# A change to a kernel

A Trainium2 kernel in raw Bass. Each change is traced through the code before it is run; then its result is given, and at the end why.

## The inputs

From the reference program:

~~~python
D_MODEL = 1024
BATCH = 1
SEQ = 512
DEPTH = 2
N_MIXERS = 2
S5_GROUP = 16
S5_GROUPS = D_MODEL // S5_GROUP
S5_STATE = 64
N_HEADS = 16
HEAD_DIM = D_MODEL // N_HEADS
IDX_HEADS = 8
IDX_DIM = 64
TOPK_MAX = 256
Q_BLOCK = 128
ROPE_THETA = 10000.0
D_FF = ((8 * D_MODEL // 3 + 255) // 256) * 256
N_S5 = (DEPTH + 1) // 2
N_DSA = DEPTH // 2
DSA_PROJ = 3 * D_MODEL + IDX_HEADS * IDX_DIM + IDX_DIM + IDX_HEADS
EPS = 1e-6
DEPTH_2 = 1
HEAD_DIM_2 = 64
MEM_LEN = 256
NORM_EPS = 1e-6
NEG = -1e30
SCALE = HEAD_DIM_2 ** -0.5
A_HEADS = 4
A_CONFIGS = ((128, 1), (512, 4), (2048, 16))
B_HEADS = 4
SB_BLOCK = 128
C_HEADS = 4
C_KV_HEADS = 2
C_WINDOW = 128
D_HEADS = 4
MOBA_BLOCK = 256
MOBA_TOPK = 3
MOBA_QCHUNK = 16
BAND_BLOCK = 128
REL_BUCKETS = 32
REL_MAX_DIST = 2048
A_BIAS_LO = 0
C_BIAS_LO = A_HEADS
D_BIAS_LO = A_HEADS + C_HEADS
REL_HEADS = A_HEADS + C_HEADS + D_HEADS
X_HEADS = 4
X_HEAD_DIM = 64
X_W = X_HEADS * X_HEAD_DIM
X_SCALE = X_HEAD_DIM ** -0.5
def setup_inputs(seed=0):
    out = dict(first_inputs(seed))
    for name, value in second_inputs(seed + 1).items():
        if name != "x":
            out[name + "_2"] = value
    return out
def setup_inputs(seed=0):
    import zlib
    import numpy as np
    out = dict(_drawn_inputs(seed))
    spreads = {}
    factors = {'s5_lambda_re': 8.0,
     'dsa_q_norm': 8.0,
     'dsa_k_norm': 8.0,
     'g_mix_2': 3.471,
     'g_group_2': 4.552,
     'sinks_2': 8.0,
     'g_cross_2': 8.0,
     'g_mem_2': 8.0,
     'g_mlp_2': 4.118,
     'g_final_2': 2.745}
    for name, (base, spread) in spreads.items():
        noise = np.random.default_rng([zlib.crc32(name.encode()), seed]).standard_normal(out[name].shape)
        drawn = base * np.exp(spread * noise) if base else spread * noise
        out[name] = jnp.asarray(drawn.astype(out[name].dtype))
    for name, factor in factors.items():
        out[name] = (out[name] * factor).astype(out[name].dtype)
    return out
~~~

## The kernel

This version passes the check below. Parts that the changes do not touch are left out, as marked.

~~~python
from contextlib import ExitStack
import numpy as np
import concourse.bass as bass
from concourse import mybir
F32 = mybir.dt.float32
F32R = mybir.dt.float32r
I32 = mybir.dt.int32
ALU = mybir.AluOpType
ACT = mybir.ActivationFunctionType
AX = mybir.AxisListType
P = 128
S = 512
D = 1024
TB = S // P
KT = D // P
EPS = 1e-6
NEG = -1e30
G, GH, GP = 64, 16, 64
CH = P // GH
NC = S // CH
# ... lines 21 to 23 left out
HD = 64
# ... lines 25 to 28 left out
DSA_W = 3 * D + NI * HD + HD + NI
# ... lines 30 to 38 left out
SLOT = 2048
GAINS = ["norm_mix0", "norm_mix1", "norm_ffn0", "norm_ffn1", "g_mix", "g_cross", "g_mem", "g_mlp", "g_group"]
def shape_constants():
    f = np.float32
    row, col = np.arange(P)[:, None], np.arange(P)[None, :]
    masks = np.stack([np.where(col <= row, 0, NEG), col >= row, col < row], 1).astype(f)
    inv = f(10000.0) ** (-np.arange(0, HD, 2, dtype=f) / f(HD))
    ang = np.arange(S, dtype=f)[:, None] * inv[None, :]
    cos, sin = np.cos(ang).astype(f), np.sin(ang).astype(f)
    rope = np.stack([np.concatenate([cos, cos], 1), np.concatenate([-sin, sin], 1)])
    rope = np.ascontiguousarray(rope.reshape(2, TB, P, HD).transpose(2, 0, 1, 3))
    dist = np.arange(BIAS_W) - (P - 1)
    n = np.maximum(dist, 0)
    big = 16 + (np.log(np.maximum(n, 1).astype(f) / f(16)) / f(np.log(128.0)) * f(16)).astype(np.int32)
    bucket = np.where(n < 16, n, np.minimum(big, BUCKETS - 1))
    times = np.where(dist >= 0, (n <= 128).astype(int) + (n % 4 == 0) + (n % 16 == 0), 0)
    basis = np.zeros((BUCKETS + 3, BIAS_W), f)
    basis[bucket, np.arange(BIAS_W)] = 1
    basis[BUCKETS] = np.where(times > 0, np.log(np.maximum(times, 1)), NEG)
    basis[BUCKETS + 1] = np.where((dist >= 0) & (dist < 128), 0, NEG)
    basis[BUCKETS + 2] = np.where(dist >= 0, 0, NEG)
    pick = np.zeros((3, NREL), f)
    pick[np.arange(NREL) // 4, np.arange(NREL)] = 1
    sign = np.where(np.arange(P) < GP, 1, -1).astype(f)[:, None]
    return {
        "c_ident": np.eye(P, dtype=f), "c_masks": masks, "c_rope": rope, "c_basis": basis, "c_pick": pick,
        "c_sign": sign,
    }
GLU_SLOT, GLU_SLOTS = 0, 8
FFN_SLOT = [8, 61]
FFN_DOWN = [4, 4, 4, 4, 4, 2]
DSA_SLOT = 42
WO_SLOT = 57
HIN_SLOT = 95
MEM_SLOT = 107
HOUT_SLOT = 109
XQ_SLOT = 113
XO_SLOT = 114
MLP_SLOT = [115, 131]
SLOTS = 147
FFN_TILE, HIN_TILE, MEM_TILE, XQ_TILE, MLP_TILE = [0, 22], 44, 52, 53, [54, 62]
GLU_PANEL, FFN_PANEL, DSA_PANEL, WO_PANEL, HIN_PANEL = 0, [4, 16], 6, 14, 18
MEM_PANEL, HOUT_PANEL, XO_PANEL, MLP_PANEL = 20, 21, 23, [25, 27]
FFN_HID, MLP_HID = [0, 22], [44, 52]
def program(nc, w, out):
    with ExitStack() as ctx:
        def sem(name):
            return ctx.enter_context(nc.semaphore(name))
        def fixed(name, shape, dt=F32):
            return ctx.enter_context(nc.sbuf_tensor(name, shape, dt))
        x_res = fixed("x_res", [P, TB, D])
        xT_hi = fixed("xT_hi", [P, KT, S], F32R)
        xT_lo = fixed("xT_lo", [P, KT, S], F32R)
        raw = fixed("raw", [P, 2, SLOT])
        w_hi = fixed("w_hi", [P, 2, SLOT], F32R)
        w_lo = fixed("w_lo", [P, 2, SLOT], F32R)
        arena = fixed("arena", [P, 2 * FT * S])
        spare = fixed("spare", [P, 3072])
        ident = fixed("ident", [P, P])
        masks = fixed("masks", [P, 3, P])
        sign = fixed("sign", [P, 1])
        gain_rows = fixed("gain_rows", [len(GAINS) * KT, P])
# ... lines 101 to 106 stand in the diff
        rstd = fixed("rstd", [P, 64])
        r8 = fixed("r8", [P, G])
        neg_max = fixed("neg_max", [P, 4])
        row_sum = fixed("row_sum", [P, 4])
        inv_sum = fixed("inv_sum", [P, 4])
        sinks = fixed("sinks", [P, 4])
        sinks_neg = fixed("sinks_neg", [P, 4])
        rope = fixed("rope", [P, 2, TB, HD])
        rope_q = fixed("rope_q", [P, 2, TB, HD])
        rope_k = fixed("rope_k", [P, 2, TB, HD])
        gain_qk = fixed("gain_qk", [P, 2, HD])
        head_ss = fixed("head_ss", [P, 3, 8])
        head_rs = fixed("head_rs", [P, 3, 8])
        w_idx = fixed("w_idx", [P, TB, NI])
        top = fixed("top", [P, 8])
        above = fixed("above", [P, 1])
        sink_e = fixed("sink_e", [P, 4])
        PS = ctx.enter_context(nc.psum_tensor("PS", [P, 8, 512], F32))
        KB = 1024
        region_at = {n: nc.lookup_mloc(t).addr for n, t in (
            ("arena", arena), ("spare", spare), ("x_hi", xT_hi), ("x_lo", xT_lo), ("w_hi", w_hi), ("w_lo", w_lo), ("raw", raw),
            ("x_res", x_res), ("rope_q", rope_q), ("rope_k", rope_k))}
        def place(name, where, at, shape, dt=F32):
            return nc.alloc_sbuf_tensor_at(name, shape, dt, offset=region_at[where] + at)
        u = place("u", "arena", 0, [NC, G, CH, GH])
        y = place("y", "arena", 0, [NC, NB, CH, P])
        xp = place("xp", "arena", 32 * KB, [NC, CH, D])
        tab_c = place("tab_c", "arena", 32 * KB, [P, G, NC])
        tab_s = place("tab_s", "arena", 48 * KB, [P, G, NC])
        b_n = place("b_n", "arena", 64 * KB, [P, G, GH])
        b_s = place("b_s", "arena", 68 * KB, [P, G, GH])
        c_n = place("c_n", "arena", 72 * KB, [P, G, GH])
        c_s = place("c_s", "arena", 76 * KB, [P, G, GH])
        decay = place("decay", "arena", 80 * KB, [P, GB, NC])
        tmp_b = place("tmp_b", "arena", 82 * KB, [P, GB, CH, GH])
        pw_r = place("pw_r", "spare", 0, [P, G, CH + 1])
        pw_i = place("pw_i", "spare", 2304, [P, G, CH + 1])
        pw_rs = place("pw_rs", "spare", 4608, [P, G, CH + 1])
        pw_is = place("pw_is", "spare", 6912, [P, G, CH + 1])
        uT = place("uT", "x_hi", 0, [P, G, NC])
        nat_b = place("nat_b", "x_lo", 0, [G, 3, GP, GH])
        nat_c = place("nat_c", "x_hi", 0, [P, NB, 3, GP])
        nat_l = place("nat_l", "x_lo", 12 * KB, [G, 2, 2, GP])
        out_a = [place("out_a0", "x_lo", 0, [P, GB, CH + 1, GH]), place("out_a1", "x_res", 8704, [P, GB, CH + 1, GH]),
                 place("out_a2", "raw", 8 * KB, [P, GB, CH + 1, GH])]
        out_b = place("out_b", "w_lo", 12 * KB, [P, GB, CH, GH])
        in_w = place("in_w", "x_lo", 4608, [P, GB, CH, GH])
        small = place("small", "w_hi", 0, [P, 32, G])
        in_t = place("in_t", "w_hi", 0, [P, GB, 2, GP])
        in_s = place("in_s", "w_hi", 4 * KB, [P, GB, 2, GP])
        taps = place("taps", "w_hi", 8 * KB, [P, GB, CH, GH])
        lag = place("lag", "w_hi", 12 * KB, [GH, GB, CH, GH])
        bar = place("bar", "w_lo", 0, [P, 2, G, GH])
        prod1 = place("prod1", "w_lo", 0, [P, G, NC // 4])
        prod2 = place("prod2", "w_lo", 4 * KB, [P, G, NC // 4])
        part1 = place("part1", "w_lo", 0, [P, GB, NC // 2])
        part2 = place("part2", "w_lo", 4 * KB, [P, GB, NC // 2])
        spin_p = place("spin_p", "spare", 9216, [P, 6, G])
        half_p = [place("half_p0", "x_lo", 8704, [P, (G - GB * POOL_TABLES) * NC // 4]), place("half_p1", "x_lo", 12 * KB, [P, (G - GB * POOL_TABLES) * NC // 4])]
        spin = place("spin", "rope_q", 0, [P, 6, G])
        v1 = place("v1", "w_lo", 0, [P, GB, NC])
        v2 = place("v2", "w_lo", 2 * KB, [P, GB, NC])
# ... lines 169 to 193 left out
        ki_raw = place("ki_raw", "spare", 0, [P, TB, HD + NI])
        relu_i = place("relu_i", "spare", 2 * KB, [P, 2, 512])
        ki_n = place("ki_n", "spare", 8 * KB, [P, TB, HD])
        ki_c = place("ki_c", "spare", 1152, [P, TB, HD])
        ki_st = place("ki_st", "spare", 9 * KB, [P, TB, 3, HD])
# ... lines 199 to 234 left out
        ld_x, ld_lam, ld_par, ld_rows, ld_const, ld_late, ld_res, stored = (
            sem("ld_x"), sem("ld_lam"), sem("ld_par"), sem("ld_rows"), sem("ld_const"), sem("ld_late"), sem("ld_res"), sem("stored"))
# ... lines 237 to 241 left out
        s5_par, s5_outa, s5_outb, s5_inw, s5_dec, s5_skip = sem("s5_par"), sem("s5_outa"), sem("s5_outb"), sem("s5_inw"), sem("s5_dec"), sem("s5_skip")
        s5_step, s5_spin, s5_tab, s5_half = sem("s5_step"), sem("s5_spin"), sem("s5_tab"), sem("s5_half")
        s5_lag, s5_lag_sb, s5_taps, s5_zero = sem("s5_lag"), sem("s5_lag_sb"), sem("s5_taps"), sem("s5_zero")
        s5_int, s5_int_sb, s5_v, s5_rot, s5_cz, s5_y, s5_gelu = (
            sem("s5_int"), sem("s5_int_sb"), sem("s5_v"), sem("s5_rot"), sem("s5_cz"), sem("s5_y"), sem("s5_gelu"))
        x_final = sem("x_final")
        ld_qk, qk_tables = sem("ld_qk"), sem("qk_tables")
        head_sq_done, head_sum, head_rstd, head_norm, head_sin, head_cos, head_done = (
            sem("head_sq_done"), sem("head_sum"), sem("head_rstd"), sem("head_norm"), sem("head_sin"), sem("head_cos"), sem("head_done"))
        head_t, head_t_sb = sem("head_t"), sem("head_t_sb")
        ki_squared = sem("ki_squared")
        ki_sq, ki_rs, ki_done, ki_t, ki_t_sb = sem("ki_sq"), sem("ki_rs"), sem("ki_done"), sem("ki_t"), sem("ki_t_sb")
        idx_dot, idx_relu, idx_sum, idx_chosen = sem("idx_dot"), sem("idx_relu"), sem("idx_sum"), sem("idx_chosen")
        q_padded, at_dot, at_logit, at_max, at_prob, at_turn, at_turn_sb, at_pv, at_inv, at_out = (
            sem("q_padded"), sem("at_dot"), sem("at_logit"), sem("at_max"), sem("at_prob"), sem("at_turn"),
            sem("at_turn_sb"), sem("at_pv"), sem("at_inv"), sem("at_out"))
        ld_bias, bias_row, bias_row_sb, bias_out, ld_bias_t = (
            sem("ld_bias"), sem("bias_row"), sem("bias_row_sb"), sem("bias_out"), sem("ld_bias_t"))
        grp_sq, grp_rstd, grp_norm = sem("grp_sq"), sem("grp_rstd"), sem("grp_norm")
        ld_mem, mem_sq, mem_rstd, mem_norm, ld_last = sem("ld_mem"), sem("mem_sq"), sem("mem_rstd"), sem("mem_norm"), sem("ld_last")
        gains_t, gains_sb = sem("gains_t"), sem("gains_sb")
        block = ctx.enter_context(nc.Block())
        def f32(ap):
            return ap.bitcast(F32)
        dsa_units = []
        for b in range(TB):
            for h in range(NH):
                mask = masks[:, 0, :] if b == 0 else chosen[:, BLK[b]:BLK[b] + P * (b + 1)]
                dsa_units.append((qT[:, h // 2, P * b:P * b + P], kT[:, h // 2, 0:P * (b + 1)], mask,
                                  [v_dsa[:, k, P * (h // 2):P * (h // 2) + P] for k in range(b + 1)], h % 2,
                                  o_nat[:, b, HD * h:HD * h + HD], None))
        def hybrid_units(group):
            q_at, k_at, rel, v, v_at = {"a": (0, 2, 0, v_ab, 0), "b": (4, 6, None, v_ab, 256),
                                        "c": (8, 10, 4, v_cd, 0), "d": (12, 14, 8, v_cd, 128)}[group]
            units = []
            for b in range(TB):
                for h in range(4):
                    first = max(0, b - 1) if group == "c" else 0
                    k_tile = (0, 1, 1, 0)[h] if group == "c" else h // 2
                    v_head = h // 2 if group == "c" else h
                    v_cols = slice(v_at + P * (v_head // 2), v_at + P * (v_head // 2) + P)
                    o_at = 256 * "abcd".index(group) + HD * h
                    units.append((hqk[:, q_at + h // 2, P * b:P * b + P],
                                  hqk[:, k_at + k_tile, P * first:P * (b + 1)],
                                  None if rel is None else bias[:, rel + h, 0:P * (b + 1 - first)][:, ::-1],
                                  [v[:, k, v_cols] for k in range(first, b + 1)], v_head % 2,
                                  o_nat[:, b, o_at:o_at + HD], h if group == "c" else None))
            return units
        soft_units = hybrid_units("a") + hybrid_units("c") + hybrid_units("d")
        stick_units = hybrid_units("b")
        mem_units = [(qxT[:, h // 2, P * b:P * b + P], kxT[:, h // 2, :], None,
                      [vx[:, m, P * (h // 2):P * (h // 2) + P] for m in range(2)], h % 2,
                      ox[:, b, HD * h:HD * h + HD], None)
                     for b in range(TB) for h in range(4)]
        DSA_UNIT, SOFT_UNIT, STICK_UNIT, MEM_UNIT = 0, 64, 112, 128
        def head_copied(e):
            return TB * (DSA_PANEL + 1 + (e >= TB)) + e + 1
        @block.sync
        def _(sp):
            for j, name in ((0, "s5_lambda_re"), (1, "s5_lambda_im")):
                for half in range(2):
                    sp.dma_start(nat_l[:, j, half, :], w[name][0]).then_inc(ld_lam, 16)
# ... lines 304 to 309 stand in the diff
            sp.dma_start(skip[:, :, :].rearrange("p g h -> p (g h)"), w["s5_d"][0:1, :].broadcast_to([GH, D])).then_inc(ld_rows, 16)
            def slot_free(g):
                sp.wait_ge(w_split, g - 1)
            def put(par, dst, src):
                sp.dma_start(dst, src).then_inc(w_raw[par], 16)
            def load_pair(par, a, b, n):
                v = raw[:, par, 0:KT * 2 * n].rearrange("p (k t n) -> p k t n", t=2, n=n)
                put(par, v[:, :, 0, :], a)
                put(par, v[:, :, 1, :], b)
            def load_rows(par, src, n):
                m = src.shape[1]
                v = raw[:, par, 0:m * n].rearrange("p (k n) -> p k n", n=n)
                put(par, v[:, 0:m // 2, :], src[:, 0:m // 2, :])
                put(par, v[:, m // 2:m, :], src[:, m // 2:m, :])
            def tiles(ap):
                return ap.rearrange("(k p) n -> p k n", p=P)
            glu = tiles(w["s5_w_glu"][0])
            for j in range(4):
                for k in range(0, KT, 4):
                    g = GLU_SLOT + 2 * j + k // 4
                    if g >= 2:
                        slot_free(g)
                    v = raw[:, g % 2, :].rearrange("p (k t n) -> p k t n", t=2, n=256)
                    put(g % 2, v[:, :, 0, :], glu[:, k:k + 4, 256 * j:256 * j + 256])
                    put(g % 2, v[:, :, 1, :], glu[:, k:k + 4, D + 256 * j:D + 256 * j + 256])
                    if g == 0:
                        sp.wait_ge(s5_zero, 1)
                        for b in range(NB):
                            sp.wait_ge(s5_lag_sb, b + 1)
                            if b >= 1:
                                sp.wait_ge(s5_y, b)
                            for s in range(CH):
                                sp.dma_start(taps[GH * s:GH * s + GH, :, s:CH, :].rearrange("p g t h -> p g (t h)"),
                                             lag[:, :, 0:CH - s, :].rearrange("p g t h -> p g (t h)")).then_inc(s5_taps, 16)
                if j == 0:
                    sp.wait_ge(s5_gelu, NB)
                    sp.dma_start(x_res[:, :, :], w["x"].rearrange("(b p) d -> p b d", p=P)).then_inc(ld_res, 16)
            def ffn_loads(layer):
                up = tiles(w["ffn_w_gate_up"][layer])
                down = tiles(w["ffn_w_down"][layer])
                g0 = FFN_SLOT[layer]
                with sp.Fori(0, FT // 2) as i:
                    for j in range(2):
                        slot_free(i * 2 + (g0 + j))
                        v = raw[:, (g0 + j) % 2, :].rearrange("p (k t n) -> p k t n", t=2, n=P)
                        put((g0 + j) % 2, v[:, :, 0, :], up[:, :, bass.ds(i * (2 * P) + j * P, P)])
                        put((g0 + j) % 2, v[:, :, 1, :], up[:, :, bass.ds(i * (2 * P) + (FF + j * P), P)])
                g0 += FT
                with sp.Fori(0, 2) as i:
                    k = 0
                    for j, m in enumerate(FFN_DOWN):
                        slot_free(i * len(FFN_DOWN) + (g0 + j))
                        load_rows((g0 + j) % 2, down[:, k:k + m, bass.ds(i * 512, 512)], 512)
                        k += m
            ffn_loads(0)
            def panel_loads(g0, src, n, kt=KT):
                for k in range(0, kt, 4):
                    slot_free(g0 + k // 4)
                    load_rows((g0 + k // 4) % 2, src[:, k:k + 4, :], n)
            w_in = tiles(w["dsa_w_in"][0])
            panel_loads(DSA_SLOT, w_in[:, :, 3 * D:3 * D + 512], 512)
# ... lines 371 to 377 left out
            sp.wait_ge(hid_done, FFN_HID[1] + FT + 2)
            sp.dma_start(basis[:, :], w["c_basis"]).then_inc(ld_bias, 16)
            sp.dma_start(table[0:BUCKETS, :], w["rel_table_2"]).then_inc(ld_bias, 16)
            sp.dma_start(table[BUCKETS:BUCKETS + 3, :], w["c_pick"]).then_inc(ld_bias, 16)
# ... lines 382 to 387 left out
            for j, c in enumerate((768, 1024, 1536)):
# ... lines 389 to 394 left out
            for j, c in enumerate((2048, 2304)):
# ... lines 396 to 413 left out
            sp.wait_ge(w_used, HIN_SLOT + 12)
            sp.dma_start(mem[:, :, :], w["mem_2"].rearrange("(b p) d -> p b d", p=P)).then_inc(ld_mem, 16)
# ... lines 416 to 421 left out
            sp.dma_start(g_last[:, :], w["g_final_2"].rearrange("(a d) -> a d", a=1).broadcast_to([P, D])).then_inc(ld_last, 16)
            up, down = tiles(w["w_up_2"][0]), tiles(w["w_down_2"][0])
            for part in range(MLP_PARTS):
                g0 = MLP_SLOT[part]
                with sp.Fori(0, MT // 4) as i:
# ... lines 427 to 432 left out
                with sp.Fori(0, 2) as i:
# ... lines 434 to 437 left out
            for tb in range(TB):
                sp.wait_ge(x_final, tb + 1)
                sp.dma_start(out[P * tb:P * tb + P, :], x_out[:, tb, :]).then_inc(stored, 16)
            sp.wait_ge(stored, 16 * TB)
        @block.gpsimd
        def _(pool):
# ... lines 444 to 452 left out
            pool.wait_ge(ld_const, 16 * 2)
            for half in range(2):
                link(pool.tensor_scalar(half_mask[:, half:half + 1], sign[:, :], 1.0 - 2 * half, 0.0, ALU.mult, ALU.max))
# ... lines 456 to 461 left out
            pool.tensor_tensor(skip[:, :, :], skip[:, :, :], ident[0:GH, 0:GH].unsqueeze(1).broadcast_to([GH, G, GH]), ALU.mult).then_inc(s5_skip, 1)
# ... lines 463 to 466 left out
            q_re, q_im = (small[:, i, :].unsqueeze(2).broadcast_to([P, G, GH]) for i in (15, 16))
# ... lines 468 to 474 left out
            def output_rest(b):
                gs = slice(GB * b, GB * b + GB)
                cn = c_n[:, gs, :].unsqueeze(2).broadcast_to([P, GB, CH, GH])
                cs = c_s[:, gs, :].unsqueeze(2).broadcast_to([P, GB, CH, GH])
                pr = pw_r[:, gs, 1:CH + 1].unsqueeze(3).broadcast_to([P, GB, CH, GH])
                pi = pw_is[:, gs, 1:CH + 1].unsqueeze(3).broadcast_to([P, GB, CH, GH])
# ... lines 481 to 486 left out
            def rotated(o_r, o_i, x_r, x_i, y_r, y_i, groups, n):
                y_r, y_i = (y.unsqueeze(2).broadcast_to([P, groups, n]) for y in (y_r, y_i))
# ... lines 489 to 559 left out
            def head_rsqrt(n):
# ... lines 561 to 563 left out
                rsqrt(head_rs[:, n % 2, :], head_ss[:, n % 2, :], 8, 1.0 / HD).then_inc(head_rstd, 1)
            def head_cosine(e, table, tb):
# ... lines 566 to 571 left out
                pool.tensor_tensor(head_c[:, e % 2, :].rearrange("p (h d) -> p h d", d=HD),
                                   head_n[:, e % 3, :].rearrange("p (h d) -> p h d", d=HD),
                                   table[:, 0, tb, :].unsqueeze(1).broadcast_to([P, 8, HD]), ALU.mult).then_inc(head_cos, 1)
            pool.wait_ge(qk_tables, 1)
            split_run(DSA_SLOT + 2, 1)
            for tb in range(TB):
                if tb == TB - 1:
                    split_run(DSA_SLOT + 3, 1)
                head_cosine(tb, rope, tb)
            split_run(DSA_SLOT + 4, 1)
            pool.wait_ge(ki_sq, 1)
            rsqrt(head_rs[:, 2, 0:TB], head_ss[:, 2, 0:TB], TB, 1.0 / HD).then_inc(ki_rs, 1)
# ... lines 584 to 594 left out
            split_run(DSA_SLOT + 13, 2)
            def invert_sum(units, u0, e):
                c, sink = slice(e % 4, e % 4 + 1), units[e][6]
                pool.wait_ge(at_prob, u0 + e + 1)
                if e >= 4:
                    pool.wait_ge(at_out, u0 + e - 3)
                if sink is not None:
                    link(pool.tensor_tensor(row_sum[:, c], row_sum[:, c], sink_e[:, c], ALU.add))
                pool.tensor_tensor(inv_sum[:, c], row_sum[:, c], minus_one[:, 0:1], ALU.pow).then_inc(at_inv, 1)
            def pad_queries(units, u0, first=0, last=None, soft=True):
                n = len(units)
                for t in range(first, n if last is None else last):
                    if soft and t >= 4:
                        invert_sum(units, u0, t - 4)
                    if u0 + t >= 4:
                        pool.wait_ge(at_dot, u0 + t - 3)
                    pool.tensor_tensor(q_pad[:, (u0 + t) % 4, :], units[t][0], half_mask[:, t % 2:t % 2 + 1].broadcast_to([P, P]),
                                       ALU.mult).then_inc(q_padded, 1)
                if soft and last is None:
                    for e in range(n - 4, n):
                        invert_sum(units, u0, e)
            pool.wait_ge(head_done, 5 * TB)
            pool.wait_ge(head_t_sb, 20)
            pad_queries(dsa_units, DSA_UNIT, 0, 4)
            split_run(WO_SLOT, 1)
            pad_queries(dsa_units, DSA_UNIT, 4, 44)
            split_run(WO_SLOT + 1, 1)
            pad_queries(dsa_units, DSA_UNIT, 44)
            split_run(WO_SLOT + 2, 3)
            norm_rstd(2)
            split_run(WO_SLOT + 5, 1)
            ffn_split(1)
            split_run(HIN_SLOT + 2, 10)
            pool.wait_ge(t_free, HIN_TILE + 10)
            pad_queries(soft_units, SOFT_UNIT, 0, 4)
            split_run(MEM_SLOT, 1)
            pad_queries(soft_units, SOFT_UNIT, 4, 14)
            split_run(MEM_SLOT + 1, 1)
            pad_queries(soft_units, SOFT_UNIT, 14)
            pad_queries(stick_units, STICK_UNIT, 0, 10, soft=False)
            pool.wait_ge(mem_sq, 2)
            rsqrt(rstd[:, 32:34], ssq[:, 32:34], 2, 1.0 / D).then_inc(mem_rstd, 1)
            pad_queries(stick_units, STICK_UNIT, 10, soft=False)
            pool.wait_ge(grp_sq, 4 * TB)
            rsqrt(rstd[:, 16:32], ssq[:, 16:32], 16, 1.0 / 256).then_inc(grp_rstd, 1)
            split_run(MEM_SLOT + 2, 2)
            split_run(HOUT_SLOT + 2, 3)
            norm_rstd(4)
            split_run(HOUT_SLOT + 5, 1)
            pool.wait_ge(t_free, XQ_TILE + 3)
            pad_queries(mem_units, MEM_UNIT)
            split_run(XQ_SLOT + 2, 1)
            norm_rstd(5)
            split_run(XO_SLOT + 2, 1)
            for part in range(MLP_PARTS):
                g0 = MLP_SLOT[part] + 2
                with pool.Fori(0, MT // 4) as i:
                    for j in range(2):
                        split_rest(i * 2 + (g0 + j), (g0 + j) % 2)
                split_run(g0 + MT // 2, MT // 2)
            norm_rstd(6)
        @block.scalar
# ... lines 657 to 663 stand in the diff
                n = w[name].shape[0] * KT
                act.dma_start(gain_rows[row:row + n, :], w[name].rearrange("a (k p) -> (a k) p", p=P)).then_inc(ld_late, 16)
                row += n
            act.dma_start(rope[:, :, :, :], w["c_rope"]).then_inc(ld_qk, 16)
            for j, name in enumerate(("dsa_q_norm", "dsa_k_norm")):
                act.dma_start(gain_qk[:, j, :], w[name][0:1, :].broadcast_to([P, HD])).then_inc(ld_qk, 16)
            act.dma_start(sinks[:, :], w["sinks_2"][0:1, :].broadcast_to([P, 4])).then_inc(ld_qk, 16)
            steps = [0]
            def link(ins):
                ins.then_inc(a_step, 1)
                steps[0] += 1
                act.wait_ge(a_step, steps[0])
            def square(first, last):
                act.wait_ge(ld_x, 16)
                for s in range(first, last):
                    if s >= 1:
                        act.wait_ge(s5_sq, s)
                    act.activation(junk[:, :], xp[:, s, :], ACT.Square, accum_out=ssq[0:NC, s:s + 1]).then_inc(s5_sq, 1)
            act.wait_ge(s5_nat, 1)
            act.activation(small[:, 1:3, :].rearrange("p a g -> p (a g)"), PS[:, 0, 0:2 * G], ACT.Copy).then_inc(s5_nat_sb, 1)
            act.wait_ge(s5_nat, 2)
            act.activation(b_n[:, :, :].rearrange("p g h -> p h g"),
                           PS[:, 1:3, :].rearrange("p b (h g) -> p (b h) g", g=G), ACT.Copy).then_inc(s5_nat_sb, 1)
            act.wait_ge(s5_nat, 3)
            act.activation(b_s[:, :, :].rearrange("p g h -> p h g"),
                           PS[:, 3:5, :].rearrange("p b (h g) -> p (b h) g", g=G), ACT.Copy).then_inc(s5_nat_sb, 1)
            square(0, 3)
            act.wait_ge(s5_ang, 1)
            act.activation(small[:, 12, :], small[:, 11, :], ACT.Sin).then_inc(s5_sin, 1)
            act.activation(small[:, 13, :], small[:, 11, :], ACT.Sin, scale=0.5).then_inc(s5_sin, 1)
            square(3, CH)
            act.wait_ge(s5_nat, 4)
            act.activation(c_n[:, :, :].rearrange("p g h -> p (g h)"), PS[:, 5:7, :].rearrange("p b n -> p (b n)"), ACT.Copy).then_inc(s5_nat_sb, 1)
            act.wait_ge(s5_nat, 5)
            act.activation(c_s[:, 0:G // 2, :].rearrange("p g h -> p (g h)"), PS[:, 7, :], ACT.Copy).then_inc(s5_nat_sb, 1)
            act.wait_ge(s5_nat, 6)
            act.activation(c_s[:, G // 2:G, :].rearrange("p g h -> p (g h)"), PS[:, 1, :], ACT.Copy).then_inc(s5_nat_sb, 1)
            act.wait_ge(gains_t, 1)
            act.activation(gains[:, :], PS[:, 0, 0:len(GAINS) * KT], ACT.Copy).then_inc(gains_sb, 1)
            act.wait_ge(s5_rstd, 1)
            for s in range(CH):
                act.activation(u[:, :, s, :], xp[:, s, :].rearrange("p (g h) -> p g h", h=GH), ACT.Copy,
                               scale=rstd[0:NC, s:s + 1]).then_inc(s5_u, 1)
            def gelu(b):
                act.wait_ge(s5_y, b + 1)
                act.activation(y[:, b, :, :].rearrange("p t (g h) -> p g t h", h=GH),
                               PS[0:NC, 6:8, :].rearrange("p b (g t h) -> p (b g) t h", t=CH, h=GH), ACT.Gelu_apprx_tanh).then_inc(s5_gelu, 1)
            def decay_out(b):
                if b >= 1:
                    act.wait_ge(s5_cz, b)
                act.activation(decay[:, :, 1:NC], r8[:, GB * b:GB * b + GB].unsqueeze(2).broadcast_to([P, GB, NC - 1]), ACT.Copy).then_inc(s5_dec, 1)
            def maps_out(b):
                act.wait_ge(s5_int, b + 1)
                if b >= 1:
                    act.wait_ge(s5_v, b)
                pt = PS[:, 2:4, :].rearrange("p b (g r q) -> p (b g) r q", r=2, q=GP)
                act.activation(in_t[:, :, :, :], pt, ACT.Copy)
                act.activation(in_s[:, :, 0, :], pt[:, :, 1, :], ACT.Copy)
                act.activation(in_s[:, :, 1, :], pt[:, :, 0, :], ACT.Copy, scale=-1.0).then_inc(s5_int_sb, 1)
                act.wait_ge(s5_lag, b + 1)
                if b >= 1:
                    act.wait_ge(s5_taps, 16 * CH * b)
                act.activation(lag[:, :, :, :].rearrange("p g t h -> p (g t h)"),
                               PS[0:GH, 0:2, :].rearrange("p b n -> p (b n)"), ACT.Copy).then_inc(s5_lag_sb, 1)
            act.wait_ge(s5_spin, 1)
            maps_out(0)
            for q in range(8):
                act.wait_ge(s5_ut, q + 1)
                act.activation(uT[:, GB * q:GB * q + GB, :].rearrange("p g c -> p (g c)"), PS[:, q, :], ACT.Copy).then_inc(s5_ut_sb, 1)
            decay_out(0)
            for b in range(1, NB):
                maps_out(b)
                decay_out(b)
                gelu(b - 1)
            def turn_hi(j0, n, gain=None, width=S, dst=xT_hi, view=None, banks=4, k0=0):
                for k in range(k0, n):
                    act.wait_ge(turned, j0 + k + 1)
                    o, i = dst[:, k, 0:width], PS[:, k % banks, 0:width]
                    if view:
                        o, i = view(o, i)
                    act.activation(o, i, ACT.Copy, scale=1.0 if gain is None else gains[:, gain * KT + k:gain * KT + k + 1]).then_inc(x_hi_done, 1)
            def round_slot(g, par, use):
                act.wait_ge(w_raw[par], use * 32)
                if not isinstance(g, int) or g >= 2:
                    act.wait_ge(w_used, g - 1)
                act.activation(w_hi[:, par, :], raw[:, par, :], ACT.Copy).then_inc(w_rounded, 1)
# ... lines 750 to 802 left out
            def head_turned(pi, dst, at):
                for j in range(4):
                    act.wait_ge(head_t, 4 * pi + j + 1)
                    act.activation(dst[:, at + j, :], PS[:, j, :], ACT.Copy).then_inc(head_t_sb, 1)
            g = DSA_SLOT
            round_run(g + 2, 1)
            for tb in range(TB):
# ... lines 810 to 814 left out
                act.activation(head_n[:, tb % 3, :], PS[:, 4 + tb, :], ACT.Copy).then_inc(n_free, 1)
            round_run(g + 4, 1)
            act.wait_ge(w_used, g + 3)
            act.activation(ki_raw[:, :, :], PS[:, 4:8, 0:HD + NI], ACT.Copy).then_inc(n_free, TB)
            act.wait_ge(n_free, TB * (DSA_PANEL + 3))
            act.activation(ki_c[:, :, :], ki_raw[:, :, 0:HD], ACT.Square).then_inc(ki_squared, 1)
            for j in range(4):
                round_run(g + 5 + 2 * j, 1)
                for tb in range(TB):
# ... lines 824 to 831 left out
                    act.activation(head_n[:, e % 3, :], PS[:, 4 + tb, :], ACT.Copy).then_inc(n_free, 1)
                if j == 0:
                    head_turned(0, qiT, 0)
                    for head in range(2):
                        act.wait_ge(ki_t, head + 1)
                        act.activation(kiT[head][:, :], PS[:, head, :], ACT.Copy).then_inc(ki_t_sb, 1)
                    for e in range(3 * NI):
# ... lines 839 to 842 left out
                        act.activation(relu_i[:, e % 2, 0:n], PS[:, e % 4, 0:n], ACT.Relu, scale=HD ** -0.5).then_inc(idx_relu, 1)
                else:
                    head_turned(j, qT if j < 3 else kT, (0, 0, 4, 0)[j])
            for j in range(2):
                round_run(g + 13 + 2 * j, 1)
                for tb in range(TB):
# ... lines 849 to 851 left out
                    act.activation(v_dsa[:, tb, 512 * j:512 * j + 512], PS[:, 4 + tb, :], ACT.Copy).then_inc(n_free, 1)
                if j == 0:
                    head_turned(4, kT, 4)
            def attend_act(units, u0, stick=False, late_slot=(None, 0)):
                n = len(units)
                for t in range(n + 3):
                    if t == late_slot[0]:
                        round_run(late_slot[1], 1)
                    if stick and t < n:
                        cols = units[t][1].shape[1]
# ... lines 862 to 873 left out
                    if 0 <= e < n:
                        cols = units[e][1].shape[1]
# ... lines 876 to 878 left out
                        act.activation(probT[:, e % 2, 0:cols], PS[:, 3 + e % 2, 0:cols], ACT.Copy).then_inc(at_turn_sb, 1)
                    if not stick and t < n:
                        cols, sink = units[t][1].shape[1], units[t][6]
# ... lines 882 to 884 left out
                        if sink is not None:
                            act.activation(sink_e[:, t % 4:t % 4 + 1], sinks[:, sink:sink + 1], ACT.Exp, bias=m)
# ... lines 887 to 911 left out
            def tiles_out(g, ti, dst, scale=1.0, width=S):
                pair = ti % 2
                act.wait_ge(t_first, ti + 1)
                act.activation(dst[:, 0, :], PS[:, 2 * pair, 0:width], ACT.Copy, scale=scale)
                act.wait_ge(w_used, g + 1)
                act.activation(dst[:, 1, :], PS[:, 2 * pair + 1, 0:width], ACT.Copy, scale=scale).then_inc(t_free, 1)
            for j in range(8):
                tiles_out(HIN_SLOT + j, HIN_TILE + j, hqk[:, 2 * j:2 * j + 2, :], HD ** -0.5 if j % 2 == 0 else 1.0)
                round_run(HIN_SLOT + j + 2, 1)
                if j == 0:
                    act.wait_ge(bias_row, 1)
                    act.activation(bias_v[:, 0:512], PS[0:NREL, 4, :], ACT.Copy)
                    act.activation(bias_v[:, 512:BIAS_W], PS[0:NREL, 5, 0:BIAS_W - 512], ACT.Copy).then_inc(bias_row_sb, 1)
# ... lines 925 to 930 left out
            for j, (dst, n) in enumerate(((v_ab, 512), (v_cd, 384))):
                g = HIN_SLOT + 8 + 2 * j
                round_run(g + 2, 1)
                for tb in range(TB):
                    panel_wait(HIN_PANEL + j, tb, g + 1)
                    act.activation(dst[:, tb, :], PS[:, 4 + tb, 0:n], ACT.Copy).then_inc(n_free, 1)
# ... lines 937 to 947 left out
            act.activation(vx[:, 0, :], PS[:, 4, 0:MEM], ACT.Copy)
            act.wait_ge(w_used, MEM_SLOT + 2)
            act.activation(vx[:, 1, :], PS[:, 5, 0:MEM], ACT.Copy).then_inc(n_free, TB)
# ... lines 951 to 956 left out
            tiles_out(XQ_SLOT, XQ_TILE, qxT, HD ** -0.5)
# ... lines 958 to 978 left out
        def _(dve):
# ... lines 980 to 1003 left out
            dve.wait_ge(ld_const, 16 * 2)
# ... lines 1005 to 1038 left out
            ts(pt(16), pt(16), sign[:, 0:1], None, ALU.mult).then_inc(s5_q, 1)
            qr = pt(15).unsqueeze(2).broadcast_to([P, G, GH])
            qi = pt(16).unsqueeze(2).broadcast_to([P, G, GH])
# ... lines 1042 to 1050 left out
            def cmul(o_r, o_i, x_r, x_i, y_r, y_i, n, s1, s2, groups=G):
                y_r, y_i = (y.unsqueeze(2).broadcast_to([P, groups, n]) for y in (y_r, y_i))
# ... lines 1053 to 1062 left out
            link(ts(pw_rs[:, :, :], pw_r[:, :, :], sign[:, 0:1], None, ALU.mult))
            ts(pw_is[:, :, :], pw_i[:, :, :], sign[:, 0:1], -1.0, ALU.mult, ALU.mult).then_inc(s5_par, 1)
# ... lines 1065 to 1094 left out
            def over_k(ap, b, n):
                return ap[:, GB * b:GB * b + GB, :].unsqueeze(2).broadcast_to([P, GB, n, GH])
            def output_map(b):
                o = out_a[b % 3]
                gs = slice(GB * b, GB * b + GB)
                p_re, p_im = (t[:, gs, 0:CH + 1].unsqueeze(3).broadcast_to([P, GB, CH + 1, GH]) for t in (pw_rs, pw_i))
# ... lines 1101 to 1106 left out
            def input_map(b):
                gs = slice(GB * b, GB * b + GB)
                p_re, p_im = (t[:, gs, 0:CH][:, :, ::-1].unsqueeze(3).broadcast_to([P, GB, CH, GH]) for t in (pw_r, pw_is))
# ... lines 1110 to 1173 left out
            dve.wait_ge(ld_late, 16 * 8)
# ... lines 1175 to 1213 left out
            dve.wait_ge(ld_qk, 16 * 4)
            for j, (dst, scale) in enumerate(((rope_q, HD ** -0.5), (rope_k, 1.0))):
                g = gain_qk[:, j, :].unsqueeze(1).broadcast_to([P, TB, HD])
                link(tt(dst[:, 0, :, :], rope[:, 0, :, :], g, ALU.mult))
                for half in range(2):
                    to, of = slice(32 * half, 32 * half + 32), slice(32 - 32 * half, 64 - 32 * half)
                    g = gain_qk[:, j, of].unsqueeze(1).broadcast_to([P, TB, 32])
                    link(tt(dst[:, 1, :, to], rope[:, 1, :, to], g, ALU.mult))
                if scale != 1.0:
                    link(ts(dst[:, :, :, :], dst[:, :, :, :], scale, None, ALU.mult))
            ts(sinks_neg[:, :], sinks[:, :], -1.0, None, ALU.mult).then_inc(qk_tables, 1)
            def swap_halves(ap):
                return ap.rearrange("p (h t d) -> p h t d", t=2, d=HD // 2)[:, :, ::-1, :]
            def head_sums(n):
# ... lines 1228 to 1230 left out
                dve.tensor_reduce(head_ss[:, n % 2, :], head_sq[:, n % 2, :].rearrange("p (h d) -> p h d", d=HD),
                                  AX.X, ALU.add).then_inc(head_sum, 1)
            def head_scale(n):
# ... lines 1234 to 1236 left out
                hn = head_n[:, e % 3, :].rearrange("p (h d) -> p h d", d=HD)
                tt(hn, hn, head_rs[:, n % 2, :].unsqueeze(2).broadcast_to([P, 8, HD]), ALU.mult).then_inc(head_norm, 1)
            def head_sine(e, table, tb):
# ... lines 1240 to 1246 left out
                sin = table[:, 1, tb, :].rearrange("p (t d) -> p t d", t=2).unsqueeze(1).broadcast_to([P, 8, 2, HD // 2])
                tt(stage[:, pi % 2, tb, :].rearrange("p (h t d) -> p h t d", t=2, d=HD // 2),
# ... lines 1249 to 1254 left out
            for t in range(TB + 1):
                if t < TB:
                    head_sine(t, rope, t)
# ... lines 1258 to 1261 left out
            ts(w_idx[:, :, :], ki_raw[:, :, HD:HD + NI], NI ** -0.5, None, ALU.mult)
            dve.wait_ge(ki_rs, 1)
            link(tt(ki_n[:, :, :], ki_raw[:, :, 0:HD], head_rs[:, 2, 0:TB].unsqueeze(2).broadcast_to([P, TB, HD]), ALU.mult))
            for half in range(2):
                to, of = slice(32 * half, 32 * half + 32), slice(32 - 32 * half, 64 - 32 * half)
                link(tt(ki_c[:, :, to], ki_n[:, :, of], rope[:, 1, :, to], ALU.mult))
            link(tt(ki_n[:, :, :], ki_n[:, :, :], rope[:, 0, :, :], ALU.mult))
# ... lines 1269 to 1284 left out
            def choose_rounds(b, first, last):
# ... lines 1286 to 1288 left out
                if first == 0:
                    link(tt(sc[:, n - P:n], sc[:, n - P:n], masks[:, 0, :], ALU.add))
# ... lines 1291 to 1294 left out
            def choose(b):
# ... lines 1296 to 1303 left out
                link(dve.tensor_tensor_scan(sn[:, 0:n], one[:, 0:1].broadcast_to([P, n]), eq[:, 0:n], 0.0, ALU.mult, ALU.add))
# ... lines 1305 to 1336 left out
            def attend_dve(units, u0, stick=False):
                n = len(units)
                for t in range(n + 3):
                    if t < n:
                        cols, add, sink = units[t][1].shape[1], units[t][2], units[t][6]
# ... lines 1342 to 1347 left out
                        if stick:
                            dve.wait_ge(at_logit, u0 + t + 1)
                            rest, diagonal = stay[t % 2][:, 0:cols], slice(cols - P, cols)
                            link(tt(rest[:, diagonal], rest[:, diagonal], masks[:, 1, :], ALU.max))
                            link(tt(lg[:, diagonal], lg[:, diagonal], masks[:, 2, :], ALU.mult))
                            dve.tensor_tensor_scan(rest[:, ::-1], rest[:, ::-1], one[:, 0:1].broadcast_to([P, cols]), 1.0,
# ... lines 1354 to 1370 left out
                    if e >= 0:
# ... lines 1372 to 1374 left out
                        if stick:
                            dve.tensor_copy(o, PS[:, 5 + e % 2, HD * half:HD * half + HD]).then_inc(at_out, 1)
                            continue
                        dve.wait_ge(at_inv, u0 + e + 1 - (len(stick_units) if u0 > STICK_UNIT else 0))
                        ts(o, PS[:, 5 + e % 2, HD * half:HD * half + HD], inv_sum[:, c], None, ALU.mult).then_inc(at_out, 1)
# ... lines 1380 to 1391 left out
            for tb in range(TB):
                y4 = o_nat[:, tb, :].rearrange("p (g n) -> p g n", g=4)
                tt(y4, y4, rstd[:, 16 + 4 * tb:20 + 4 * tb].unsqueeze(2).broadcast_to([P, 4, 256]), ALU.mult).then_inc(grp_norm, 1)
# ... lines 1395 to 1429 left out
        def _(pe):
            mm, tr = pe.matmul, pe.transpose
            id64 = ident[0:64, 0:64]
            pe.wait_ge(ld_const, 16 * 2)
# ... lines 1434 to 1437 left out
            pe.wait_ge(ld_par, 16 * 6)
# ... lines 1439 to 1453 left out
            pe.wait_ge(ld_late, 16 * 8)
            tr(PS[:, 0, 0:len(GAINS) * KT], gain_rows[:, :], ident[0:len(GAINS) * KT, 0:len(GAINS) * KT]).then_inc(gains_t, 1)
# ... lines 1456 to 1522 left out
            def three(o, wgt_hi, wgt_lo, x_hi, x_lo, weights_stay, first, last):
                for n, (a, c) in enumerate(((wgt_hi, x_hi), (wgt_lo, x_hi), (wgt_hi, x_lo))):
# ... lines 1525 to 1527 left out
            def n_slot(g, par, ni, ks, hi, lo, first, last, n=512, tbs=TB, inc=1, turns=None):
                pe.wait_ge(w_split, g + 1)
                for tb in range(tbs):
# ... lines 1531 to 1534 left out
                    for j, k in enumerate(ks):
# ... lines 1536 to 1585 left out
            def ffn_pe(layer, turns):
# ... lines 1587 to 1593 left out
                with pe.Fori(0, 2) as i:
                    k = 0
                    for j, n in enumerate(FFN_DOWN):
# ... lines 1597 to 1640 left out
            def attend_pe(units, u0, banks=None):
                n = len(units)
                for t in range(n + 3):
                    if t < n:
# ... lines 1645 to 1648 left out
                        mm(PS[:, t % 3, 0:k.shape[1]], q_pad[:, (u0 + t) % 4, :], k, start=True, stop=True).then_inc(at_dot, 1)
# ... lines 1650 to 1740 left out
_INS = ["x", "s5_lambda_re", "s5_lambda_im", "s5_log_dt", "s5_b_re", "s5_b_im", "s5_c_re", "s5_c_im", "s5_d", "s5_w_glu",
        "dsa_w_in", "dsa_q_norm", "dsa_k_norm", "dsa_w_o", "ffn_w_gate_up", "ffn_w_down", "norm_mix", "norm_ffn",
        "mem_2", "rel_table_2", "g_mix_2", "w_in_2", "g_group_2", "sinks_2", "w_out_2", "g_cross_2", "g_mem_2",
        "w_xq_2", "w_xkv_2", "w_xo_2", "g_mlp_2", "w_up_2", "w_down_2", "g_final_2"]
def kernel(**inputs):
# ... lines 1746 to 1749 left out
    for name, value in {**{n: inputs[n] for n in _INS}, **shape_constants()}.items():
# ... lines 1751 to 1754 left out
        w[name] = nc.dram_tensor(f"in_{name}", a.shape, mybir.dt.from_np(a.dtype), kind="ExternalInput").ap()
# ... lines 1756 to 1759 left out
~~~

## The check

Each version is built for the chip and then run in the instruction-level simulator with its race detector on. The run must end, and the outputs must be finite and agree with the reference within bounds. A version can fail by a data race, a semaphore race, a deadlock, NaN or inf, wrong values, a read of memory that it has not written, or a refusal by the build. The simulator fills memory that was never written with NaN and refuses most reads of bytes that still belong to an earlier tile.

## Change 1, to the kernel above

~~~diff
--- before.py
+++ after.py
@@ -101,6 +101,7 @@
         gains = fixed("gains", [P, len(GAINS) * KT])
         half_neg = fixed("half_neg", [P, 64])
         minus_one = fixed("minus_one", [P, 1])
+        warm = fixed("warm", [P, 1])
         half_mask = fixed("half_mask", [P, 2])
         one = fixed("one", [P, 1])
         ssq = fixed("ssq", [P, 64])
@@ -304,6 +305,7 @@
             sp.dma_start(small[:, 0, :], w["s5_log_dt"][0:1, :].broadcast_to([P, G])).then_inc(ld_lam, 16)
             for j, name in ((0, "s5_b_re"), (1, "s5_b_im"), (2, "s5_b_re")):
                 sp.dma_start(nat_b[:, j, :, :], w[name][0]).then_inc(ld_par, 16)
+            sp.dma_start(xp[:, :, :], w["x"].rearrange("(c s) d -> c s d", s=CH)).then_inc(ld_x, 16)
             for j, name in ((0, "s5_c_re"), (1, "s5_c_im"), (2, "s5_c_re")):
                 sp.dma_start(nat_c[:, :, j, :], w[name][0].rearrange("(b g) h p -> (g h) b p", g=GB)).then_inc(ld_par, 16)
             sp.dma_start(g_row[:, :], w["norm_mix"][0:1, :].broadcast_to([P, D])).then_inc(ld_rows, 16)
@@ -657,7 +659,9 @@
         def _(act):
             act.dma_start(ident[:, :], w["c_ident"]).then_inc(ld_const, 16)
             act.dma_start(sign[:, :], w["c_sign"]).then_inc(ld_const, 16)
-            act.dma_start(xp[:, :, :], w["x"].rearrange("(c s) d -> c s d", s=CH)).then_inc(ld_x, 16)
+            act.wait_ge(ld_const, 16 * 2)
+            act.activation(warm[:, :], sign[:, :], ACT.Copy)
+            act.wait_ge(ld_par, 16 * 3)
             act.dma_start(masks[:, :, :], w["c_masks"]).then_inc(ld_late, 16)
             row = 0
             for name in ("norm_mix", "norm_ffn", "g_mix_2", "g_cross_2", "g_mem_2", "g_mlp_2", "g_group_2"):
~~~

### Trace

1. The diff in order.
- Hunk 1 adds `warm = fixed("warm", [P, 1])`, 4 bytes per partition of SBUF.
- Hunk 2 adds the load of `xp` on the sync queue, between the three `nat_b` loads and the three `nat_c` loads, incrementing `ld_x` by 16.
- Hunk 3 removes that load from the scalar queue. It adds `act.wait_ge(ld_const, 16 * 2)`, a Copy `sign` → `warm`, and `act.wait_ge(ld_par, 16 * 3)` in front of the `masks` load and the other `ld_late` loads.

2. Space. Large tensors: `x_res` 16384, `xT_hi` and `xT_lo` 32768, `raw`, `w_hi`, `w_lo` 49152, `spare` 12288. `D_FF` is 2816, so taking FT = 22 the arena is 2*22*512*4 = 90112. That makes 200704.
The small ones: `ident` 512, `masks` 1536, `gain_rows` 512, `gains` 288, `half_neg` 256, `ssq`, `rstd` and `r8` 768, the three rope tables 6144, `gain_qk` 512, `head_ss` and `head_rs` 192, `w_idx` 128 with NI = 8. The tiny ones add 152. The sum is 11000, total 211704.
The Trainium skill (SBUF) gives about 208 KiB usable, about 212,800 bytes. The remainder is about 1,100. Rounding the dozen tiny tensors up to 32 bytes costs about 240 more, and `warm` at most 32. It fits.

3. The Copy. Input `sign` is [P, 1] F32 in SBUF, output `warm` has the same shape and dtype, and ScalarE may read and write SBUF. Who writes `sign` before the read? `act.dma_start(sign[:, :], w["c_sign"]).then_inc(ld_const, 16)`. The two printed `ld_const` increments, `ident` and `sign`, total 32, and the wait asks for 32. Every increment of both DMAs is needed, so no mixture can satisfy it early. `warm` has no printed reader. Closed by `act.wait_ge(ld_const, 16 * 2)`.

4. The moved `xp` load. Writer: sync, `.then_inc(ld_x, 16)`. Reader: `act.activation(junk[:, :], xp[:, s, :], ...)` after `act.wait_ge(ld_x, 16)`, for s = 0, then 3, then 7. `ld_x` still has this one printed increment of 16, so the wait means the whole transfer. The destination starts at arena + 32 KB; `nat_b`, `nat_c` and `nat_l` lie in `x_lo` and `x_hi`, so neighbouring loads do not overlap it. Later users of those bytes were already behind uses of `xp`, and the issuing queue does not alter that. Closed for the printed lines.

5. Can the new waits block for ever? Sync issues `nat_l`, `small`, `nat_b`, `xp`, `nat_c` with no printed wait in front. `ld_par` therefore climbs to 96 without ScalarE. The `ld_late` consumers, `dve.wait_ge(ld_late, 16 * 8)` and `pe.wait_ge(ld_late, 16 * 8)`, are only delayed: `masks` plus seven gain loads make 8 DMAs, 128. No cycle.

6. What does `act.wait_ge(ld_par, 16 * 3)` mean? Writers:
- `sp.dma_start(nat_b[:, j, :, :], w[name][0]).then_inc(ld_par, 16)`, j = 0, 1, 2.
- `sp.dma_start(nat_c[:, :, j, :], ...).then_inc(ld_par, 16)`, j = 0, 1, 2.

All six are issued back to back, with only the `xp` load between the groups and no wait. The total is 96; the new wait asks for 48. Does queue order make the first 48 belong to `nat_b`? The Trainium skill (DMA: Bandwidth & Descriptors) says completion is not FIFO per issuing engine, and that two DMAs in flight on one semaphore can let a wait pass before the earlier one has landed.
Example: `nat_b` j = 0 and 1 give 32, `nat_b` j = 2 has 12 of its 16 in, and `nat_c` j = 0 has given 4. The count is 48 with `nat_b` incomplete. The wait can be met by different increments.

7. Does anything keep `nat_c` from being issued before ScalarE passes? No: sync never waits for ScalarE there. The existing consumer is `pe.wait_ge(ld_par, 16 * 6)`, all six DMAs, which is unambiguous. Compare `act.wait_ge(w_raw[par], use * 32)`: its two loads form a pair, and `slot_free(g)` in sync holds the next pair back until the slot is released. The new threshold has no such gate.

8. Does the ambiguity spoil data? Behind the wait stand only loads of `masks`, gains, rope and sinks, none of which read `nat_b`. Passing early changes timing only, so values stay right. The fault is in the semaphore discipline itself, which the race detector checks separately from memory.

9. Ranking. Space, the Copy, the moved load and liveness all close. What remains is the wait of 48 on a semaphore with 96 outstanding, present on every schedule as unordered increments. It stands at the head of the kernel, before any other new hazard could arise. The forecast is a report of a semaphore race on `ld_par`. The residual chance of passing is that the detector treats DMAs of one queue as finishing in order.

Verdict before the run: it fails with a semaphore race (chance of passing: 10 in 100).

### Result

The version failed with a semaphore race.

~~~text
SemaphoreRace: Activation (I-2365) waits for semaphore $126 ld_par >= 48, which can be met by SP (I-154) (incremented it to 16), SP (I-155) (incremented it to 32), SP (I-156) (incremented it to 48) and also by SP (I-158) (incremented it to 64), SP (I-159) (incremented it to 80), SP (I-160) (incremented it to 96): on hardware the wait may pass after either.
~~~

## Trying a fix

Step 6 of the trace already found this fault. I-154 to I-156 are the three `nat_b` loads and I-158 to I-160 the three `nat_c` loads, with the `xp` load likely I-157 between them. All six are ungated, so `ld_par >= 48` names no particular three; `>= 96` counts every one.

~~~diff
--- before.py
+++ after.py
@@ -662,5 +662,5 @@
             act.wait_ge(ld_const, 16 * 2)
             act.activation(warm[:, :], sign[:, :], ACT.Copy)
-            act.wait_ge(ld_par, 16 * 3)
+            act.wait_ge(ld_par, 16 * 6)
             act.dma_start(masks[:, :, :], w["c_masks"]).then_inc(ld_late, 16)
             row = 0
~~~

The printed increments of `ld_par` total 96, the threshold PE already uses, so no increment is left to stand in for another. Sync issues all six loads without waiting for ScalarE, so the longer wait cannot close a cycle. `masks`, gain, rope and sink loads start only later, and their readers wait for them. No space or semaphore is added. The remaining risk is a second fault around the moved `xp` load in left-out lines. Chance of passing: 93 in 100.

The patched version passed the check.

The run confirms that `ld_par >= 96`, the total of all six loads, clears the report; the patched version was not run on a chip. The fault is cured with more order than needed: the late loads now wait for the three `nat_c` loads too, which gives up the overlap that a wait for `nat_b` alone would allow. The forecast names only loads as starting later, but all later ScalarE work also stands behind the wait. A semaphore for `nat_b` alone would be narrower; `pe.wait_ge(ld_par, 16 * 6)` could then become one wait for 48 on each of the two semaphores.

## Why change 1 failed

The deciding rule is in the Trainium skill (DMA: Bandwidth & Descriptors): completion is not FIFO per issuing engine, and increments of DMAs in flight on one semaphore can fill an earlier count. Before the change the printed code had no wait on part of `ld_par`; PE asks for the full total.

The ambiguity is real on a chip. Yet the wait postponed only loads into fixed tensors and the ScalarE work after them; the printed part of that work has its own waits and reads no `nat_b`, so an early pass would change timing and likely no value (not run).

The trace in hindsight. The forecast before the first run was right, and by the true cause: steps 6 and 7 decided it. Step 8 is false where it says "Behind the wait stand only loads of `masks`, gains, rope and sinks": all later ScalarE compute stands there too. The printed compute has its own waits, such as `act.wait_ge(s5_nat, 1)`, so its conclusion holds. Step 9 is false where it puts the wait "before any other new hazard could arise": the `ld_const` wait and the Copy stand before it on ScalarE, and sync issues the `xp` load without waiting for it. They had been closed in steps 3 and 4, so the forecast stands. The byte total in step 2 recounts to 211704, without `warm`. The result settles the doubt about whether the checker takes DMAs of one queue to finish in order: for these six loads it does not. The patched version keeps `warm` and the moved `xp` load, which supports steps 2 to 4. Step 4 rested partly on left-out lines. It also misreads the readers of `xp`: `square(0, 3)` and `square(3, CH)` read s = 0 to 2 and then 3 to 7, and the `u` copies read all eight slices again after `act.wait_ge(s5_rstd, 1)`. All of them stand behind the `ld_x` wait on ScalarE, so its conclusion holds.

To carry over. When a change adds a wait for part of a semaphore's total, list every DMA that increments it and can be in flight by then; same-queue issue order does not make the first increments belong to the first loads. An increment that the wait does not count is safe if it is ordered after the wait, or after the increments that the wait counts; here the `nat_c` increments were ordered after neither.
